# Retiming the value-row transposes and dense-key steps, ordering TensorE stages by kind within each half tick, and a third transposed-weight buffer in the stick-breaking pipeline

A Trainium2 kernel in raw Bass, reviewed for correctness before it was run.

## The reference

~~~python
import math
import jax
import jax.numpy as jnp
from jax import lax
import numpy as np
D_MODEL = 1024
BATCH = 1
SEQ = 512
DEPTH = 1
DEC_BATCH = 8
DEC_SEQ = 1
PAST_LEN = 2048
PAGE_SIZE = 128
HEAD_DIM = 64
CONV_W = D_MODEL // 2
CONV_K = 3
SB_HEADS = D_MODEL // 128
SB_W = SB_HEADS * HEAD_DIM
SB_BLOCK = 128
SB_BIAS_INIT = -6.0
DIL_GROUPS = ((128, 1), (512, 4), (2048, 16))
DIL_HEADS_PER_GROUP = D_MODEL // 256
DIL_HEADS = DIL_HEADS_PER_GROUP * len(DIL_GROUPS)
DIL_W = DIL_HEADS * HEAD_DIM
DIL_OUT = DIL_HEADS_PER_GROUP * HEAD_DIM
DIL_SPAN = 128
D_FF = 4 * D_MODEL
REL_BUCKETS = 32
REL_MAX_EXACT = 16
REL_MAX_DIST = 2048
N_BRANCH = 3
RMS_EPS = 1e-6
SPLIT_SIZES = (CONV_W,) * 3 + (SB_W,) * 3 + (DIL_W,) * 3 + (D_MODEL,) * N_BRANCH
N_IN = sum(SPLIT_SIZES)
SPLIT_POINTS = tuple(int(s) for s in np.cumsum(SPLIT_SIZES)[:-1])
kernel_name = "hybrid_conv_stickbreak_dilated_decoder_step"
def rmsnorm(x, g):
    xf = x.astype(jnp.float32)
    xf = xf * lax.rsqrt(jnp.mean(xf * xf, axis=-1, keepdims=True) + RMS_EPS)
    return (xf * g.astype(jnp.float32)).astype(x.dtype)
def rel_bucket(dist):
    n = jnp.maximum(dist, 0)
    nf = jnp.maximum(n, 1).astype(jnp.float32)
    large = REL_MAX_EXACT + (jnp.log(nf / REL_MAX_EXACT) / math.log(REL_MAX_DIST / REL_MAX_EXACT)
                             * (REL_BUCKETS - REL_MAX_EXACT)).astype(jnp.int32)
    large = jnp.minimum(large, REL_BUCKETS - 1)
    return jnp.where(n < REL_MAX_EXACT, n, large)
def in_projection(h, norm_g, w_in, b_gate):
    xn = rmsnorm(h, norm_g)
    parts = jnp.split(xn @ w_in, SPLIT_POINTS, axis=-1)
    gates = tuple(jax.nn.sigmoid(parts[9 + i] + b_gate[i]) for i in range(N_BRANCH))
    return parts[0:3], parts[3:6], parts[6:9], gates
def conv_mixer(parts, prev_rows, conv_w, w_branch):
    gate_b, gate_c, h_in = parts
    u = gate_c * h_in
    t = u.shape[1]
    u_ext = jnp.concatenate([prev_rows.astype(u.dtype), u], axis=1)
    y = u_ext[:, 0:t] * conv_w[0]
    for i in range(1, CONV_K):
        y = y + u_ext[:, i:i + t] * conv_w[i]
    return (gate_b * y) @ w_branch, u_ext[:, t:]
def sb_block(q, k, v, q_pos, k_pos, b_sb):
    z = (jnp.einsum('bqhd,bkhd->bhqk', q, k).astype(jnp.float32) * (HEAD_DIM ** -0.5)
         + b_sb.astype(jnp.float32)[None, :, None, None])
    valid = k_pos[None, :] < q_pos[:, None]
    log_keep = jnp.where(valid, jax.nn.log_sigmoid(-z), 0.0)
    after = lax.cumsum(log_keep, axis=3, reverse=True) - log_keep
    a = jnp.where(valid, jnp.exp(jax.nn.log_sigmoid(z) + after), 0.0)
    return jnp.einsum('bhqk,bkhd->bqhd', a.astype(v.dtype), v)
def sb_attention(q, k, v, q_pos, k_pos, b_sb):
    b, t, h, dh = q.shape
    bq = min(SB_BLOCK, t)
    nb = t // bq
    qb = q.reshape(b, nb, bq, h, dh).transpose(1, 0, 2, 3, 4)
    pb = q_pos.reshape(nb, bq)
    o = lax.map(lambda xs: sb_block(xs[0], k, v, xs[1], k_pos, b_sb), (qb, pb))
    return o.transpose(1, 0, 2, 3, 4).reshape(b, t, h, dh)
def dilated_prompt_group(q, k, v, bias_tab, dil):
    b, s, h, dh = q.shape
    L = s // dil
    nb = -(-L // DIL_SPAN)
    lp = nb * DIL_SPAN
    bn = b * dil
    def sub(a):
        return a.reshape(b, L, dil, h, dh).transpose(0, 2, 1, 3, 4).reshape(bn, L, h, dh)
    qs = jnp.pad(sub(q), ((0, 0), (0, lp - L), (0, 0), (0, 0))).reshape(bn, nb, DIL_SPAN, h, dh)
    def key_blocks(a):
        ap = jnp.pad(sub(a), ((0, 0), (DIL_SPAN, lp - L), (0, 0), (0, 0)))
        prev = ap[:, :lp].reshape(bn, nb, DIL_SPAN, h, dh)
        cur = ap[:, DIL_SPAN:].reshape(bn, nb, DIL_SPAN, h, dh)
        return jnp.concatenate([prev, cur], axis=2)
    kb, vb = key_blocks(k), key_blocks(v)
    qi = jnp.arange(DIL_SPAN)[:, None]
    ki = jnp.arange(2 * DIL_SPAN)[None, :]
    dist = DIL_SPAN + qi - ki
    key_idx = jnp.arange(nb)[:, None, None] * DIL_SPAN + ki[None] - DIL_SPAN
    valid = (dist >= 0) & (dist <= DIL_SPAN) & (key_idx >= 0)
    bias = bias_tab[rel_bucket(dist * dil)].astype(jnp.float32).transpose(2, 0, 1)
    logits = jnp.einsum('nbqhd,nbkhd->nbhqk', qs, kb).astype(jnp.float32) * (HEAD_DIM ** -0.5) + bias
    logits = jnp.where(valid[None, :, None], logits, -jnp.inf)
    lse = jax.nn.logsumexp(logits, axis=-1)
    p = jnp.exp(logits - lse[..., None])
    o = jnp.einsum('nbhqk,nbkhd->nbqhd', p.astype(v.dtype), vb)
    o = o.reshape(bn, lp, h, dh)[:, :L].reshape(b, dil, L, h, dh).transpose(0, 2, 1, 3, 4).reshape(b, s, h, dh)
    lse = lse.transpose(0, 1, 3, 2).reshape(bn, lp, h)[:, :L].reshape(b, dil, L, h).transpose(0, 2, 1, 3).reshape(b, s, h)
    return o, lse
def dilated_sample_group(q, k_new, v_new, k_buf, v_buf, bias_tab, dil, window):
    t = q.shape[1]
    lb = k_buf.shape[1]
    kk = jnp.concatenate([k_buf, k_new], axis=1)
    vv = jnp.concatenate([v_buf, v_new], axis=1)
    steps = jnp.arange(DIL_SPAN + 1)
    idx = lb + jnp.arange(t)[:, None] - steps[None, :] * dil
    valid = idx >= 0
    idx_c = jnp.maximum(idx, 0)
    kg = kk[:, idx_c]
    vg = vv[:, idx_c]
    bias = bias_tab[rel_bucket(steps * dil)].astype(jnp.float32).T
    logits = jnp.einsum('bthd,btjhd->bhtj', q, kg).astype(jnp.float32) * (HEAD_DIM ** -0.5) + bias[:, None, :]
    logits = jnp.where(valid[None, None], logits, -jnp.inf)
    lse = jax.nn.logsumexp(logits, axis=-1)
    p = jnp.exp(logits - lse[..., None])
    o = jnp.einsum('bhtj,btjhd->bthd', p.astype(vg.dtype), vg)
    keep = min(window, kk.shape[1])
    return o, lse.transpose(0, 2, 1), kk[:, kk.shape[1] - keep:], vv[:, vv.shape[1] - keep:]
def combine_groups(outs, lses, dtype):
    w = jax.nn.softmax(jnp.stack(lses, axis=0), axis=0)
    o = jnp.sum(w[..., None] * jnp.stack(outs, axis=0).astype(jnp.float32), axis=0)
    return o.astype(dtype)
def merge_and_mlp(h, gates, y_a, y_b, y_c, w_out, norm_mlp_g, w_up, w_down):
    mixed = gates[0] * y_a + gates[1] * y_b + gates[2] * y_c
    h = h + mixed @ w_out
    hn = rmsnorm(h, norm_mlp_g)
    return h + jnp.square(jax.nn.relu(hn @ w_up)) @ w_down
def gather_pages(pool, page_table):
    g = pool[page_table]
    return g.reshape(g.shape[0], g.shape[1] * g.shape[2], g.shape[3], g.shape[4])
def layer_prompt(h, p, rel_bias):
    (norm_mix_g, w_in, b_gate, conv_w, w_br_conv, w_br_sb, b_sb, w_br_dil,
     w_out, norm_mlp_g, w_up, w_down) = p
    bsz, s, _ = h.shape
    conv_parts, sb_parts, dil_parts, gates = in_projection(h, norm_mix_g, w_in, b_gate)
    zeros = jnp.zeros((bsz, CONV_K - 1, CONV_W), h.dtype)
    y_a, conv_rows = conv_mixer(conv_parts, zeros, conv_w, w_br_conv)
    q, k, v = (a.reshape(bsz, s, SB_HEADS, HEAD_DIM) for a in sb_parts)
    pos = jnp.arange(s)
    y_b = sb_attention(q, k, v, pos, pos, b_sb).reshape(bsz, s, SB_W) @ w_br_sb
    qd, kd, vd = (a.reshape(bsz, s, DIL_HEADS, HEAD_DIM) for a in dil_parts)
    outs, lses, win_k, win_v = [], [], [], []
    for g, (window, dil) in enumerate(DIL_GROUPS):
        heads = slice(g * DIL_HEADS_PER_GROUP, (g + 1) * DIL_HEADS_PER_GROUP)
        o, lse = dilated_prompt_group(qd[:, :, heads], kd[:, :, heads], vd[:, :, heads], rel_bias[:, heads], dil)
        outs.append(o)
        lses.append(lse)
        keep = min(window, s)
        win_k.append(kd[:, s - keep:, heads])
        win_v.append(vd[:, s - keep:, heads])
    y_c = combine_groups(outs, lses, h.dtype).reshape(bsz, s, DIL_OUT) @ w_br_dil
    h = merge_and_mlp(h, gates, y_a, y_b, y_c, w_out, norm_mlp_g, w_up, w_down)
    return h, k, v, win_k, win_v, conv_rows
def layer_sample(h, p, rel_bias, pool_k, pool_v, page_table, win_k, win_v, conv_state):
    (norm_mix_g, w_in, b_gate, conv_w, w_br_conv, w_br_sb, b_sb, w_br_dil,
     w_out, norm_mlp_g, w_up, w_down) = p
    bsz, t, _ = h.shape
    conv_parts, sb_parts, dil_parts, gates = in_projection(h, norm_mix_g, w_in, b_gate)
    y_a, conv_rows = conv_mixer(conv_parts, conv_state, conv_w, w_br_conv)
    q, k, v = (a.reshape(bsz, t, SB_HEADS, HEAD_DIM) for a in sb_parts)
    k_all = jnp.concatenate([gather_pages(pool_k, page_table).astype(k.dtype), k], axis=1)
    v_all = jnp.concatenate([gather_pages(pool_v, page_table).astype(v.dtype), v], axis=1)
    past = k_all.shape[1] - t
    k_pos = jnp.arange(past + t)
    q_pos = past + jnp.arange(t)
    y_b = sb_attention(q, k_all, v_all, q_pos, k_pos, b_sb).reshape(bsz, t, SB_W) @ w_br_sb
    qd, kd, vd = (a.reshape(bsz, t, DIL_HEADS, HEAD_DIM) for a in dil_parts)
    outs, lses, new_k, new_v = [], [], [], []
    for g, (window, dil) in enumerate(DIL_GROUPS):
        heads = slice(g * DIL_HEADS_PER_GROUP, (g + 1) * DIL_HEADS_PER_GROUP)
        o, lse, kb, vb = dilated_sample_group(qd[:, :, heads], kd[:, :, heads], vd[:, :, heads],
                                              win_k[g].astype(kd.dtype), win_v[g].astype(vd.dtype),
                                              rel_bias[:, heads], dil, window)
        outs.append(o)
        lses.append(lse)
        new_k.append(kb)
        new_v.append(vb)
    y_c = combine_groups(outs, lses, h.dtype).reshape(bsz, t, DIL_OUT) @ w_br_dil
    h = merge_and_mlp(h, gates, y_a, y_b, y_c, w_out, norm_mlp_g, w_up, w_down)
    return h, k, v, new_k, new_v, conv_rows
def setup_inputs(seed: int = 0) -> dict:
    key = jax.random.key(seed)
    keys = iter(jax.random.split(key, 32))
    f32 = jnp.float32
    def normal(shape, scale):
        return jax.random.normal(next(keys), shape, f32) * scale
    n_pages = PAST_LEN // PAGE_SIZE
    n_used = DEC_BATCH * n_pages
    n_pool = n_used + (n_used + 3) // 4
    wl = [min(w, PAST_LEN) for w, _ in DIL_GROUPS]
    hg = DIL_HEADS_PER_GROUP
    return {
        'x_prompt': normal((BATCH, SEQ, D_MODEL), 1.0),
        'x_sample': normal((DEC_BATCH, DEC_SEQ, D_MODEL), 1.0),
        'cache_sb_k': normal((DEPTH, n_pool, PAGE_SIZE, SB_HEADS, HEAD_DIM), 1.0),
        'cache_sb_v': normal((DEPTH, n_pool, PAGE_SIZE, SB_HEADS, HEAD_DIM), 1.0),
        'cache_win128_k': normal((DEPTH, DEC_BATCH, wl[0], hg, HEAD_DIM), 1.0),
        'cache_win128_v': normal((DEPTH, DEC_BATCH, wl[0], hg, HEAD_DIM), 1.0),
        'cache_win512_k': normal((DEPTH, DEC_BATCH, wl[1], hg, HEAD_DIM), 1.0),
        'cache_win512_v': normal((DEPTH, DEC_BATCH, wl[1], hg, HEAD_DIM), 1.0),
        'cache_win2048_k': normal((DEPTH, DEC_BATCH, wl[2], hg, HEAD_DIM), 1.0),
        'cache_win2048_v': normal((DEPTH, DEC_BATCH, wl[2], hg, HEAD_DIM), 1.0),
        'state_conv': normal((DEPTH, DEC_BATCH, CONV_K - 1, CONV_W), 1.0),
        'page_table': jax.random.permutation(next(keys), n_pool)[:n_used].reshape(DEC_BATCH, n_pages).astype(jnp.int32),
        'norm_mix_g': 1.0 + normal((DEPTH, D_MODEL), 0.02),
        'w_in': normal((DEPTH, D_MODEL, N_IN), D_MODEL ** -0.5),
        'b_gate': normal((DEPTH, N_BRANCH, D_MODEL), 0.1),
        'conv_w': normal((DEPTH, CONV_K, CONV_W), CONV_K ** -0.5),
        'w_branch_conv': normal((DEPTH, CONV_W, D_MODEL), CONV_W ** -0.5),
        'w_branch_sb': normal((DEPTH, SB_W, D_MODEL), SB_W ** -0.5),
        'b_sb': SB_BIAS_INIT + normal((DEPTH, SB_HEADS), 0.1),
        'w_branch_dil': normal((DEPTH, DIL_OUT, D_MODEL), DIL_OUT ** -0.5),
        'w_out': normal((DEPTH, D_MODEL, D_MODEL), D_MODEL ** -0.5),
        'norm_mlp_g': 1.0 + normal((DEPTH, D_MODEL), 0.02),
        'w_mlp_up': normal((DEPTH, D_MODEL, D_FF), D_MODEL ** -0.5),
        'w_mlp_down': normal((DEPTH, D_FF, D_MODEL), D_FF ** -0.5),
        'rel_bias': normal((REL_BUCKETS, DIL_HEADS), 0.2),
        'norm_final_g': 1.0 + normal((D_MODEL,), 0.02),
    }
def reference(x_prompt, x_sample, cache_sb_k, cache_sb_v, cache_win128_k, cache_win128_v,
              cache_win512_k, cache_win512_v, cache_win2048_k, cache_win2048_v, state_conv,
              page_table, norm_mix_g, w_in, b_gate, conv_w, w_branch_conv, w_branch_sb, b_sb,
              w_branch_dil, w_out, norm_mlp_g, w_mlp_up, w_mlp_down, rel_bias, norm_final_g):
    params = (norm_mix_g, w_in, b_gate, conv_w, w_branch_conv, w_branch_sb, b_sb, w_branch_dil,
              w_out, norm_mlp_g, w_mlp_up, w_mlp_down)
    win_k_cache = (cache_win128_k, cache_win512_k, cache_win2048_k)
    win_v_cache = (cache_win128_v, cache_win512_v, cache_win2048_v)
    n_groups = len(DIL_GROUPS)
    h_p, h_s = x_prompt, x_sample
    sbk_p, sbv_p, sbk_s, sbv_s, conv_p, conv_s = [], [], [], [], [], []
    wk_p = [[] for _ in range(n_groups)]
    wv_p = [[] for _ in range(n_groups)]
    wk_s = [[] for _ in range(n_groups)]
    wv_s = [[] for _ in range(n_groups)]
    for l in range(DEPTH):
        p = tuple(a[l] for a in params)
        h_p, k, v, wk, wv, cr = layer_prompt(h_p, p, rel_bias)
        sbk_p.append(k)
        sbv_p.append(v)
        conv_p.append(cr)
        for g in range(n_groups):
            wk_p[g].append(wk[g])
            wv_p[g].append(wv[g])
        h_s, k, v, wk, wv, cr = layer_sample(h_s, p, rel_bias, cache_sb_k[l], cache_sb_v[l], page_table,
                                             tuple(c[l] for c in win_k_cache),
                                             tuple(c[l] for c in win_v_cache), state_conv[l])
        sbk_s.append(k)
        sbv_s.append(v)
        conv_s.append(cr)
        for g in range(n_groups):
            wk_s[g].append(wk[g])
            wv_s[g].append(wv[g])
    y_prompt = rmsnorm(h_p, norm_final_g)
    y_sample = rmsnorm(h_s, norm_final_g)
    sb_k_prompt = jnp.stack(sbk_p, axis=0)
    sb_v_prompt = jnp.stack(sbv_p, axis=0)
    sb_k_sample = jnp.stack(sbk_s, axis=0)
    sb_v_sample = jnp.stack(sbv_s, axis=0)
    win128_k_prompt = jnp.stack(wk_p[0], axis=0)
    win128_v_prompt = jnp.stack(wv_p[0], axis=0)
    win512_k_prompt = jnp.stack(wk_p[1], axis=0)
    win512_v_prompt = jnp.stack(wv_p[1], axis=0)
    win2048_k_prompt = jnp.stack(wk_p[2], axis=0)
    win2048_v_prompt = jnp.stack(wv_p[2], axis=0)
    win128_k_sample = jnp.stack(wk_s[0], axis=0)
    win128_v_sample = jnp.stack(wv_s[0], axis=0)
    win512_k_sample = jnp.stack(wk_s[1], axis=0)
    win512_v_sample = jnp.stack(wv_s[1], axis=0)
    win2048_k_sample = jnp.stack(wk_s[2], axis=0)
    win2048_v_sample = jnp.stack(wv_s[2], axis=0)
    conv_prompt = jnp.stack(conv_p, axis=0)
    conv_sample = jnp.stack(conv_s, axis=0)
    return (y_prompt, y_sample, sb_k_prompt, sb_v_prompt, sb_k_sample, sb_v_sample,
            win128_k_prompt, win128_v_prompt, win512_k_prompt, win512_v_prompt,
            win2048_k_prompt, win2048_v_prompt, win128_k_sample, win128_v_sample,
            win512_k_sample, win512_v_sample, win2048_k_sample, win2048_v_sample,
            conv_prompt, conv_sample)
_drawn_inputs = setup_inputs
def setup_inputs(seed=0):
    import zlib
    import numpy as np
    out = dict(_drawn_inputs(seed))
    spreads = {}
    factors = {'b_gate': 2.854,
     'b_sb': 8.0,
     'norm_mlp_g': 3.251,
     'rel_bias': 4.056,
     'norm_final_g': 2.791}
    for name, (base, spread) in spreads.items():
        noise = np.random.default_rng([zlib.crc32(name.encode()), seed]).standard_normal(out[name].shape)
        drawn = base * np.exp(spread * noise) if base else spread * noise
        out[name] = jnp.asarray(drawn.astype(out[name].dtype))
    for name, factor in factors.items():
        out[name] = (out[name] * factor).astype(out[name].dtype)
    return out
~~~

## The kernel before

This version passed the check below.

Parts that the change does not touch are left out, as marked.

~~~python
import math
from contextlib import ExitStack
import numpy as np
import concourse.bass as bass
from concourse import mybir
F32 = mybir.dt.float32
F32R = mybir.dt.float32r
BF16 = mybir.dt.bfloat16
I32 = mybir.dt.int32
ALU = mybir.AluOpType
ACT = mybir.ActivationFunctionType
AX = mybir.AxisListType
P = 128
D = 1024
S = 512
NB = 8
TOK = S + NB
HALF = TOK // 2
KC = D // P
HD = 64
SBH = 8
DIL = ((128, 1), (512, 4), (2048, 16))
NG = 3
GH = 4
PAGES = 16
QB = S // P
SCALE = HD ** -0.5
EPS = 1e-6
MASK = -1e30
DFF = 4096
BW = 512
SQ, SK, SV = 12, 16, 20
DQ, DK, DV = 24, 30, 36
CB, CC, CH = 0, 4, 8
GA = 42
# ... lines 36 to 66 left out
QUARTERS = 4
QT = DFF // P // QUARTERS
UNITS = make_units()
NUNITS = len(UNITS)
U_MLP = next(u for u, unit in enumerate(UNITS) if unit["kind"] == "up")
U_END = NUNITS - KC
TICKS = []
# ... lines 74 to 80 left out
NT = len(TICKS)
FIRST_TICK, LAST_TICK, AT = {}, {}, {}
# ... lines 83 to 88 left out
GATE_TICK = at("g0", 0, 0)
TANH = {}
# ... lines 91 to 93 left out
BRANCH_TICK = at("yc", 0, 0)
OUT_TICK = at("out", 0, 0)
UP_TICK = at("up", 0, 0)
END_TICK = FIRST_TICK[U_END]
Y_TICK = END_TICK + KC + 3
Y_PARTS = (((0, 4), (4, 4)), ((0, 3), (3, 3), (6, 2)))
GBANKS = 3
RING = [f"G{i}" for i in range(GBANKS)]
BANK, PREV = [], []
_last = {}
FIRST, LEAD = 4, 3
# ... lines 105 to 109 left out
LO = []
# ... lines 111 to 115 left out
SPLIT_AFTER, LOAD_AT = {}, {}
for _u in range(3, NUNITS):
    SPLIT_AFTER.setdefault(LAST_TICK[_u - 2] if _u < U_END else END_TICK - 4 + _u - U_END, []).append(_u)
WR = 3
MR = 8
# ... lines 121 to 123 left out
LSTEPS = GH // 2 * 2 * QB
LRING = 4
NCH = 4
KVS = 4
KV = []
# ... lines 129 to 133 left out
    KV.append(("sk", _g, 0))
for _bq in range(2):
    for _pg in range(PAGES):
        KV.append(("v", _bq, _pg))
for _g in range(NG):
    KV.append(("sv", _g, 0))
KV_FILL = []
_n = [0] * KVS
for _i, _l in enumerate(KV):
    _n[_i % KVS] += 64 if _l[0] in ("k", "v") else 16
    KV_FILL.append((_i % KVS, _n[_i % KVS]))
NK = 2 * NCH * 4
KV_SK = NK
KV_V = NK + NG
KV_SV = KV_V + 2 * PAGES
PSEQ = []
for _n_ in range(QB * SBH):
    if _n_ in (0, 6, 16, 24):
        PSEQ.append(("d", len([1 for s in PSEQ if s[0] == "d"])))
    PSEQ.append(("p", _n_))
M_OF = {step: m for m, step in enumerate(PSEQ)}
DK_TICK = (10, 13, 15, 18, 21, 23, 25, 26, 29, 31, 34, 36, 39, 42, 44, 46)
def make_plan():
    plan = [[] for _ in range(2 * NT)]
    def add(tick, stage, n=0):
        plan[int(2 * tick) + 1].append((stage, n))
    t_kv = {}
    add(at("sq", 3) + 0.5, "qz")
    for i, t in enumerate(DK_TICK):
        add(t, "dk", i)
        t_kv[2 * i] = t_kv[2 * i + 1] = t
    add(at("dq", 5) + 1, "qd_zero")
    add(at("dk", 5) + 0.5, "qd")
    s_t = max(t + 1.0, at("dk", 5) + 1.5)
    for g in range(NG):
        add(s_t + g, "s_k", g)
        t_kv[KV_SK + g] = s_t + g
    add(s_t + 2.5, "s_self")
    add(s_t + 3, "s_log")
    add(s_t + 4, "s_soft")
    for i in range(QB):
        add(at("sv", 3) + 1.5 + i, "sv_rows", i)
    s0 = 20
    for m, (what, n) in enumerate(PSEQ):
        t = s0 + m
        if what == "p" and n % 2 == 0:
            add(t, "p_scores", n)
        add(t + 0.5, "p_weights", m)
        add(t + 1, "p_scan", m)
        add(t + 2, "p_exp", m)
        add(t + 3, "p_turn", m)
        if what == "p" and n % 2:
            add(t + 4, "p_sum", n // 2)
    p_end = s0 + len(PSEQ) + 4
    for g in range(NG):
        for r in range(2):
            add(at("dv", 2 * g + 1) + 1.5 + r, "dv_rows", 2 * g + r)
    add(at("dv", 5) + 1, "dvs")
    v0 = s_t + 4.5
    for i in range(2 * PAGES):
        t = int(v0 + 1.15 * i + 1.5 * (i // PAGES))
        add(t, "v_sum", i)
        t_kv[KV_V + i] = t
        if i % PAGES == PAGES - 1:
            add(t + 0.5, "v_out", i // PAGES)
            add(t + 2, "v_red", i // PAGES)
    v_end = t
    add(at("dv", 5) + 4.5, "s_turn")
    add(at("dv", 5) + 5.5, "s_vd")
    for g in range(NG):
        t = v_end + 1.5 + g
        add(t, "s_v", g)
        t_kv[KV_SV + g] = t
    add(t + 0.5, "s_vself")
    add(t + 1, "s_vout")
    add(t + 2.5, "s_red")
    l0 = max(p_end + 1, at("dv", 5) + 2)
    add(l0 - 3, "bias_load")
    for m in range(LSTEPS):
        add(l0 + m, "l_scores", m)
        add(l0 + m + 1, "l_weights", m)
        add(l0 + m + 3, "l_sum", m)
        if m % QB == QB - 1:
            add(l0 + m + 3, "l_out", m // QB)
        add(l0 + m + 2, "l_turn", m)
    t = l0 + LSTEPS
    add(t + 1, "l_stat", 0)
    add(t + 2, "l_power")
    add(t + 2, "l_stat", 1)
    add(t + 4, "l_mul", 0)
    add(t + 5, "l_mul", 1)
    l_end = max(t + 6, v_end + 6, at("cb", 3) + 2)
    for n, t in enumerate((l_end - 0.5, l_end, max(l_end, v_end + 6) + 1)):
        add(t, "branch_split", n)
    add(BRANCH_TICK + 4, "x_again")
    for i in range(KVS, len(KV)):
        add(t_kv[i - KVS], "kv_load", i)
    return plan
PLAN = make_plan()
USES = {"S0": [], "S1": [], "TR": [], "OU": [], "Z": []}
SPOT = {}
def use(bank, *key):
    SPOT[key] = (bank, len(USES[bank]))
    USES[bank].append(key)
use("TR", "x_var", 0)
use("OU", "x_var", 1)
for _k in range(2 * NT):
    for _stage, _n in PLAN[_k]:
        if _stage == "p_scores":
            for _e in range(2):
                use(f"S{_e}", _stage, _n + _e)
        elif _stage in ("l_scores", "l_stat", "l_mul"):
            for _e in range(2):
                use(f"S{_e}", _stage, _n, _e)
        elif _stage in ("sv_rows", "dv_rows", "p_turn", "l_turn", "v_red", "s_turn", "s_vd", "s_red"):
            use("TR", _stage, _n)
        elif _stage == "l_sum":
            if _n % QB == 0:
                use("OU", "l_sum", _n // QB)
        elif _stage == "p_sum" and _n % (SBH // 2) == 0:
            use("OU", "p_sum", _n // (SBH // 2))
for _key in [("d", 0), ("d", 1), ("d", 2), ("d", 3), ("s_k", 0), ("v", 0), ("v", 1), ("s_v", 0)]:
    use("Z", *_key)
CV = {}
# ... lines 258 to 262 left out
NCV = _n
def decoder_step(nc, x, o):
    ctx = ExitStack()
    with ctx:
        def sem(name):
            return ctx.enter_context(nc.semaphore(name))
        def psum(name, dt=F32):
            return ctx.enter_context(nc.psum_tensor(name, [P, 512], dt))
# ... lines 271 to 289 left out
        R = c0 + 736 + 512
# ... lines 291 to 294 left out
        def vec(name):
            c, n = CV[name]
            return cvec[:, c:c + n]
        gmix, gmlp, gfin, bsb, bcol = vec("gmix"), vec("gmlp"), vec("gfin"), vec("bsb"), vec("bcol")
        bgate = vec("bgate").rearrange("p (b k) -> p b k", b=3)
        convw = vec("convw").rearrange("p (r t) -> p r t", r=3)
        stT = vec("st").rearrange("p (t b k) -> p t b k", t=4, b=NB)
        dmask, sel4, sel8 = vec("dmask"), vec("sel4"), vec("sel8")
        smask, eps = vec("smask"), vec("eps")
        xraw = place("xraw", [P, KC, TOK], R + 12928)
        xacc = place("xacc", [P, TOK], R + 17088)
        xsq = place("xsq", [P, 2, TOK], R + 17608)
        third = place("third", [P, 2, KC, P], R + 32544, F32R)
        xvar = place("xvar", [P, 2, TOK], R + 20208)
        sqT = place("sqT", [P, 4, TOK], R)
        skT = place("skT", [P, 4, TOK], R + 2080)
        svT = place("svT", [P, 4, TOK], R + 4160)
        sv_tok = place("sv_tok", [P, QB, 512], R + 7280)
        pz = place("pz", [P, 2, 512], R + 9360)
        psp = place("psp", [P, 2, 512], R + 10384)
        pw = place("pw", [P, 2, 512], R + 11408)
        pT = [place("pT0", [P, 512], R + 12432), place("pT1", [P, 512], c0 + 736)]
        dqT = place("dqT", [P, 6, TOK], R + 12944)
        dkT = place("dkT", [P, 6, TOK], R + 16064)
        dvT = place("dvT", [P, 6, TOK], R + 4160)
        dv_tok = place("dv_tok", [P, QB, 768], R + 19184)
        bias = place("bias", [P, GH, BW], R)
        lT = place("lT", [P, 2, 512], R + 2048)
        o_sub = place("o_sub", [P, GH // 2, S], R + 3072)
        lstat = place("lstat", [P, 2, 2, QB, GH], R + 4096)
        lg = place("lg", [P, LRING, 2, 256], R + 9360)
        share = place("share", [P, 4, S], R + 9360)
        kv = place("kv", [P, KVS, 2048], R + 22256)
        qz = place("qz", [P, NB, 4, 32], R + 30448)
        wT = place("wT", [P, PAGES * 64 + 24], R + 31496)
        o_sbT = place("o_sbT", [P, 4, TOK], R + 32544)
        o_dT = place("o_dT", [P, 2, TOK], R + 34624)
        qd = place("qd", [P, NG, NB, 2, GH * NB], R + 19184)
        oM = place("oM", [P, 512], R + 11920)
        spT = place("spT", [P, NG * P], R + 12432)
        spself = place("spself", [P, P], c0 + 736)
        vd = place("vd", [P, 256], c0 + 736 + P)
        dvs = place("dvs", [P, 2, NG, NB], R + 12816)
# ... lines 338 to 419 left out
        def split(u):
            on_dve, n = LO[u]
            return (w_lo_dve if on_dve else w_lo), n
        def open_bank(pe, *key):
            name, n = SPOT[key]
            if n:
                pe.wait_ge(read[name], n)
            return bank[name]
        def await_bank(eng, *key):
            name, n = SPOT[key]
            eng.wait_ge(written[name], n + 1)
            return bank[name]
        def await_taken(eng, *key):
            name, n = SPOT[key]
            eng.wait_ge(read[name], n + 1)
        def of(sems, *key):
            return sems[SPOT[key][0]]
        def l_step(m):
# ... lines 438 to 449 left out
        def _(sp):
# ... lines 451 to 495 left out
            def bias_load(_):
                await_bank(sp, "p_scores", QB * SBH - 1)
                sp.wait_ge(sk_out, 16)
                sp.wait_ge(qz_made, 2)
# ... lines 500 to 579 left out
        def _(act):
# ... lines 581 to 619 left out
            def gate(k, g, t, h):
# ... lines 621 to 623 left out
                part = tg[t % 4][:, g, half(h)]
                nc.scalar.activation(part, part, ACT.Tanh, scale=0.5, bias=bgate[:, g, t:t + 1]).then_inc(tanh_made, 1)
            def qz_fill(_):
                act.wait_ge(qz_zero, 3)
# ... lines 628 to 717 left out
            def l_turn(m):
                cols = 2 * P * l_step(m)[3]
                copy(lT[:, m % 2, 0:cols], await_bank(act, "l_turn", m)[:, 0:cols]).then_inc(read["TR"], 1)
            def l_out(n):
                jp, sub = n // 2, n % 2
                src = await_bank(act, "l_sum", n)
                if sub:
                    copy(in_order(o_sub[:, jp, :]), by_residue(src[:, :])).then_inc(read["OU"], 1)
                else:
                    copy(o_dT[:, jp, 0:S], src[:, :]).then_inc(read["OU"], 1)
            def l_powers(_):
                act.wait_ge(l_less, 1)
                nc.scalar.activation(share[0:GH, 0:2, :], share[0:GH, 0:2, :], ACT.Exp).then_inc(l_power, 1)
            def s_soft(_):
                act.wait_ge(s_log_made, 1)
                nc.scalar.activation(slog[:], slog[:], ACT.Exp, bias=scol[:, 0:1],
                                     accum_out=scol[:, 1:2]).then_inc(s_exp_made, 1)
            def s_turn(_):
                src = await_bank(act, "s_turn", 0)
                link(copy(spT[:], src[:, 0:NG * P]))
                copy(spself[0:24, :], src[0:24, NG * P:512]).then_inc(read["TR"], 1)
            def s_vd(_):
                copy(vd[0:24, :], await_bank(act, "s_vd", 0)[0:24, 0:256]).then_inc(read["TR"], 1)
            def s_red(_):
                src = await_bank(act, "s_red", 0)
                copy(o_dT[:, :, S:TOK].rearrange("p t (q j) -> p q t j", q=2),
                     src[:, 0:16].rearrange("p (q t j) -> p q t j", q=2, t=2)).then_inc(read["TR"], 1)
            def branch_split(n):
                if n == 0:
                    await_bank(act, "l_sum", GH - 1)
                    act.wait_ge(kv_used, len(KV))
                    act.wait_ge(dk_out, 16)
                    act.wait_ge(cb_made, 8)
                if n == 1:
                    await_taken(act, "p_sum", QB - 1)
                    await_taken(act, "v_red", 1)
                if n == 2:
# ... lines 755 to 828 left out
        def _(dve):
# ... lines 830 to 849 left out
            def x_sum(kc):
                dve.wait_ge(xsq_made, kc + 1)
                if kc == 0:
                    nc.vector.tensor_copy(xacc[:], xsq[:, 0, :]).then_inc(xacc_made, 1)
                else:
                    dve.wait_ge(xacc_made, kc)
# ... lines 856 to 863 left out
            for h in range(2):
                src = await_bank(dve, "x_var", h)
                dve.wait_ge(xln_made, h + 1)
                nc.vector.tensor_scalar(xvar[:, 0, half(h)], src[:, 0:HALF], 1.0 / D, EPS, ALU.mult,
                                        ALU.add).then_inc(of(read, "x_var", h), 1)
            for h in range(2):
                dve.wait_ge(xroot_made, h + 1)
                link(polish(rstd[:, half(h)], xvar[:, 0, half(h)], xvar[:, 1, half(h)]))
            nc.vector.tensor_scalar(bgate[:], bgate[:], 0.5, None, ALU.mult).then_inc(bgate_made, 1)
            plain = dict(sq=sqT, sk=skT, sv=svT, dq=dqT, dk=dkT, dv=dvT)
            def take(k):
# ... lines 875 to 878 left out
                if kind in plain:
                    if kind == "dv" and tile == 0 and h == 0:
                        dve.wait_ge(sv_out, 16)
                        await_bank(dve, "sv_rows", QB - 1)
                    dve.wait_ge(made, k + 1)
                    if kind in ("dq", "dk", "dv") and tile >= 2:
# ... lines 885 to 916 left out
                elif kind in ("g0", "g1", "g2"):
                    if k == GATE_TICK:
                        dve.wait_ge(dv_out, 16)
                        await_bank(dve, "dv_rows", 2 * NG - 1)
                        dve.wait_ge(dvs_made, 1)
                    if kind == "g0" and tile == 2 and h == 0:
                        dve.wait_ge(l_made, LSTEPS)
                    if kind == "g0" and tile == 3 and h == 0:
                        await_bank(dve, "l_sum", GH - 1)
                        dve.wait_ge(l_done, 2)
                    if kind == "g0" and tile >= 4 and h == 0:
# ... lines 928 to 986 left out
            def y_sum(n):
# ... lines 988 to 991 left out
                if n % KC == 0:
                    nc.vector.tensor_copy(part, ysq[:, n % 2]).then_inc(yacc_made, 1)
                else:
                    dve.wait_ge(yacc_made, n - n // KC)
                    tt(part, part, ysq[:, n % 2], ALU.add).then_inc(yacc_made, 1)
            def y_root(h):
                dve.wait_ge(yln_made, h + 1)
# ... lines 999 to 1007 left out
            def convolve(tile):
                if tile == 0:
                    await_bank(dve, "p_sum", QB - 1)
                seq = convu[:, tile % 2, :]
                y = convy[:, tile, :]
# ... lines 1013 to 1015 left out
                link(stt(y[:, 0:S], seq[:, 0:S], w0, y[:, 0:S], ALU.mult, ALU.add))
                link(stt(y[:, S:TOK], stT[:, tile, :, 1], w1, y[:, S:TOK], ALU.mult, ALU.add))
                link(nc.vector.tensor_copy(utail[:, tile, :], seq[:, S:2 + TOK]))
                stt(y[:, S:TOK], stT[:, tile, :, 0], w0, y[:, S:TOK], ALU.mult, ALU.add).then_inc(conv_made, 1)
            def p_scan(m):
                what, n = PSEQ[m]
                keys = slice(0, P * (n // SBH + 1)) if what == "p" else slice(0, 512)
                z, l, w_ = pz[:, m % 2, keys], psp[:, m % 2, keys], pw[:, m % 2, keys]
                dve.wait_ge(p_lnmade, m + 1)
                if m >= 2:
                    await_bank(dve, "p_turn", m - 2)
                link(stt(l, z, 0.0, l, ALU.max, ALU.add))
                carry = 0.0 if what == "p" or n == 0 else dcar[:, 0:1]
                link(nc.vector.tensor_tensor_scan(w_[:, ::-1], l[:, ::-1], l[:, ::-1], carry, ALU.add, ALU.bypass))
                if what == "d":
                    link(nc.vector.tensor_copy(dcar[:], w_[:, 0:1]))
                tt(w_, w_, z, ALU.subtract).then_inc(p_wmade, 1)
            def p_turn(m):
                what, n = PSEQ[m]
                if what == "p":
                    cols = P * (n // SBH + 1)
                    nc.vector.tensor_copy(pT[n % 2][:, 0:cols], await_bank(dve, "p_turn", m)[:, 0:cols]).then_inc(read["TR"], 1)
            def l_scores(m):
                jp, sub, i, blocks = l_step(m)
                n, end = P * blocks, BW if sub else 256
                if m == 0:
                    await_bank(dve, "p_sum", QB - 1)
                    dve.wait_ge(bias_in, 16)
                if m >= LRING:
                    await_bank(dve, "l_turn", m - LRING)
                logits = lg[:, m % LRING, :, 0:n]
                for e in range(2):
                    src = await_bank(dve, "l_scores", m, e)
                    stt(logits[:, e, :], src[:, 0:n], SCALE, bias[:, 2 * jp + e, end - n:end],
                        ALU.mult, ALU.add).then_inc(of(read, "l_scores", m, e), 1)
                for e in range(2):
                    await_taken(dve, "l_scores", m, e)
                nc.vector.tensor_reduce(lstat[:, 0, sub, i, 2 * jp:2 * jp + 2], logits, AX.X, ALU.max,
                                        negate=True).then_inc(l_made, 1)
            def l_stat(kind):
                own, sub, both = share[0:GH, 0, :], share[0:GH, 1, :], share[0:GH, 0:2, :]
                low, more = share[0:GH, 2, :], share[0:GH, 3, :]
                srcs = [await_bank(dve, "l_stat", kind, n)[0:GH, :] for n in range(2)]
                if kind == 0:
                    await_bank(dve, "l_turn", LSTEPS - 1)
                    nc.vector.tensor_copy(own, srcs[0]).then_inc(of(read, "l_stat", 0, 0), 1)
                    nc.vector.tensor_copy(in_order(sub), by_residue(srcs[1])).then_inc(of(read, "l_stat", 0, 1), 1)
                    for n in range(2):
                        await_taken(dve, "l_stat", 0, n)
                    link(tt(low, own, sub, ALU.min))
                    tt(both, low.unsqueeze(1).to_broadcast([GH, 2, S]), both, ALU.subtract).then_inc(l_less, 1)
                else:
                    dve.wait_ge(l_power, 1)
                    tt(low, srcs[0], own, ALU.mult).then_inc(of(read, "l_stat", 1, 0), 1)
                    tt(in_order(more), by_residue(srcs[1]), in_order(sub), ALU.mult).then_inc(of(read, "l_stat", 1, 1), 1)
                    for n in range(2):
                        await_taken(dve, "l_stat", 1, n)
# ... lines 1073 to 1075 left out
            def l_mul(jp):
                parts = (o_dT[:, jp, 0:S], o_sub[:, jp, :])
                for sub in range(2):
                    await_taken(dve, "l_sum", 2 * jp + sub)
                    src = await_bank(dve, "l_mul", jp, sub)
                    tt(parts[sub], parts[sub], src[:, :], ALU.mult).then_inc(of(read, "l_mul", jp, sub), 1)
                for sub in range(2):
                    await_taken(dve, "l_mul", jp, sub)
                tt(parts[0], parts[0], parts[1], ALU.add).then_inc(l_done, 1)
            def v_out(bq):
                dve.wait_ge(kv_used, KV_V + PAGES * (bq + 1))
                if bq == 0:
                    await_bank(dve, "p_sum", QB - 1)
                else:
                    await_bank(dve, "v_red", bq - 1)
                src = bank[SPOT["v", bq][0]]
                tt(oM[:].rearrange("p (h d) -> p h d", h=SBH), src[:, :].rearrange("p (h d) -> p h d", h=SBH),
                   dmask.unsqueeze(2).to_broadcast([P, SBH, HD]), ALU.mult).then_inc(oM_made, 1)
                dve.wait_ge(oM_made, bq + 1)
                nc.vector.memset(scol[:, 7:8], 0.0).then_inc(of(read, "v", bq), 1)
            def s_log(_):
                dve.wait_ge(s_raw_made, 1)
# ... lines 1098 to 1107 left out
                dve.wait_ge(s_log_made, 1)
                nc.vector.memset(scol[:, 3:4], 0.0).then_inc(of(read, "s_k", 0), 1)
            def s_soft(_):
                dve.wait_ge(s_exp_made, 1)
# ... lines 1112 to 1115 left out
            def s_vout(_):
# ... lines 1117 to 1119 left out
                tt(oM[:].rearrange("p (h d) -> p h d", h=8), src[:, :].rearrange("p (h d) -> p h d", h=8),
                   smask.unsqueeze(2).to_broadcast([P, 8, HD]), ALU.mult).then_inc(oM_made, 1)
            def branch_split(n):
                src, t, w_ = ((convy, 0, 4), (o_sbT, 4, 4), (o_dT, 8, 2))[n]
                dve.wait_ge(bin_hi, n + 1)
                tt(binl[:, t:t + w_, :], src[:], binh[:, t:t + w_, :].bitcast(F32), ALU.subtract).then_inc(bin_lo, 1)
            def h_gain(t):
                if t >= 2:
                    dve.wait_ge(hn_hi, t - 1)
                dve.wait_ge(dve_took, at("out", t) + 1)
                nc.vector.tensor_scalar(hn[:, t % 2, :], hT[:, t, :], gmlp[:, t:t + 1], None, ALU.mult).then_inc(hn_made, 1)
            def h_sum(t):
                dve.wait_ge(h2_made, t + 1)
                if t == 0:
                    nc.vector.tensor_copy(hacc[:], h2[:]).then_inc(hacc_made, 1)
                else:
                    dve.wait_ge(hacc_made, t)
# ... lines 1137 to 1171 left out
        def _(pe):
# ... lines 1173 to 1176 left out
            def first_ticks():
# ... lines 1178 to 1193 left out
                for h in range(2):
                    dst = open_bank(pe, "x_var", h)
                    mm(dst[:, 0:HALF], ones[:], xacc[:, half(h)], True, True).then_inc(of(written, "x_var", h), 1)
            def project(k, part):
                u, (kind, k0, nkc, what, tile), h, last = TICKS[k]
                act_h, act_l, a0 = source[what]
                if part == 0:
# ... lines 1201 to 1205 left out
                    elif k >= UP_TICK:
                        pe.wait_ge(read[BANK[k]], len(USES[BANK[k]]))
                    if kind in ("ya", "yb", "yc"):
                        pe.wait_ge(bin_lo, 1 + ("ya", "yb", "yc").index(kind))
# ... lines 1210 to 1224 left out
            def tokens(i):
                return slice(P * i, P * i + P)
            def rows_of(stage, n, srcs):
                dst = open_bank(pe, stage, n)
                for t, src in enumerate(srcs):
                    ins = turn(dst[:, P * t:P * t + P], src)
                ins.then_inc(of(written, stage, n), 1)
            def sv_rows(i):
                pe.wait_ge(dve_took, at("sv", 3) + 1)
                rows_of("sv_rows", i, [svT[:, t, tokens(i)] for t in range(4)])
            def dv_rows(n):
                g, r = n // 2, n % 2
                pe.wait_ge(dve_took, at("dv", 2 * g + 1) + 1)
                rows_of("dv_rows", n, [dvT[:, 2 * g + t, tokens(i)] for i in (2 * r, 2 * r + 1) for t in range(2)])
            def dk(i):
                ci, bb = i // 4, i % 4
                if i == 0:
# ... lines 1242 to 1253 left out
                ins.then_inc(kv_used, 2)
            def p_scores(n):
                i = n // SBH
                keys = P * (i + 1)
# ... lines 1258 to 1262 left out
                    mm(dst[e][:, 0:keys], sqT[rows, t, P * i:P * i + P], skT[rows, t, 0:keys], True, False)
                for e in range(2):
                    mm(dst[e][:, keys - P:keys], identb[:], maskb[:], False,
                       True).then_inc(of(written, "p_scores", n + e), 1)
            def p_turn(m):
                what, n = PSEQ[m]
                pe.wait_ge(p_amade, m + 1)
                dst = open_bank(pe, "p_turn", m)
                for b in range(n // SBH + 1 if what == "p" else 4):
                    ins = turn(dst[:, P * b:P * b + P], pw[:, m % 2, P * b:P * b + P])
                ins.then_inc(written["TR"], 1)
            def p_sum(r):
                i, t = r // (SBH // 2), r % (SBH // 2)
                for e in range(2):
                    await_taken(pe, "p_turn", M_OF["p", 2 * r + e])
                await_taken(pe, "sv_rows", i)
                dst = open_bank(pe, "p_sum", i) if t == 0 else bank["OU"]
                for b in range(i + 1):
                    for e in range(2):
                        c = P * t + HD * e
                        ins = mm(dst[HD * e:HD * e + HD, P * t:P * t + P], sv_tok[:, b, c:c + HD],
                                 pT[e][:, P * b:P * b + P], b == 0, b == i, tile_position=(0, HD * e))
                if t == SBH // 2 - 1:
                    ins.then_inc(written["OU"], 1)
            def v_sum(n):
                bq, pg = n // PAGES, n % PAGES
                i = KV_V + n
                if pg == 0:
                    open_bank(pe, "v", bq)
                    await_taken(pe, "p_turn", M_OF["d", NCH - 1])
                out = bank[SPOT["v", bq][0]]
                pe.wait_ge(kv_in[KV_FILL[i][0]], KV_FILL[i][1])
                for j in range(4):
                    c = 64 * pg + 8 * (4 * bq + j)
                    ins = mm(out[32 * j:32 * j + 32, :], wT[:, c:c + 32], kv[:, i % KVS, 512 * j:512 * j + 512],
                             pg == 0, pg == PAGES - 1, tile_position=(0, 32 * j))
                ins.then_inc(kv_used, 1)
            def v_red(bq):
                pe.wait_ge(oM_made, bq + 1)
                dst = open_bank(pe, "v_red", bq)
                for t in range(4):
                    ins = mm(dst[:, 4 * t:4 * t + 4], oM[:, P * t:P * t + P], sel4, True, True)
                ins.then_inc(written["TR"], 1)
            def s_k(g):
                i = KV_SK + g
                if g == 0:
# ... lines 1309 to 1320 left out
                ins.then_inc(kv_used, 1)
            def s_self(_):
                out = bank[SPOT["s_k", 0][0]]
                pe.wait_ge(dve_took, at("dk", 5) + 1)
                for g in range(NG):
                    for t in range(2):
# ... lines 1327 to 1329 left out
                ins.then_inc(s_raw_made, 1)
            def s_turn(_):
                pe.wait_ge(s_soft_made, 1)
                dst = open_bank(pe, "s_turn", 0)
                for g in range(NG):
                    turn(dst[:, P * g:P * g + P], slog[:, g, 0:P])
                turn(dst[0:24, NG * P:512], sself[:].rearrange("p g n -> p (g n)")).then_inc(written["TR"], 1)
            def s_vd(_):
                pe.wait_ge(dvs_made, 1)
                dst = open_bank(pe, "s_vd", 0)
                for t in range(2):
                    ins = turn(dst[0:24, P * t:P * t + P], dvs[:, t].rearrange("p g b -> p (g b)"))
                ins.then_inc(written["TR"], 1)
            def s_v(g):
                i = KV_SV + g
                if g == 0:
                    open_bank(pe, "s_v", 0)
                    await_taken(pe, "s_vd", 0)
                out = bank[SPOT["s_v", 0][0]]
                pe.wait_ge(kv_in[KV_FILL[i][0]], KV_FILL[i][1])
# ... lines 1350 to 1355 left out
                ins.then_inc(kv_used, 1)
            def s_vself(_):
                out = bank[SPOT["s_v", 0][0]]
                for bq in range(2):
# ... lines 1360 to 1363 left out
            def s_red(_):
                pe.wait_ge(oM_made, 3)
                dst = open_bank(pe, "s_red", 0)
                for bq in range(2):
                    for t in range(2):
                        c = 256 * bq + P * t
                        ins = mm(dst[:, 8 * bq + 4 * t:8 * bq + 4 * t + 4], oM[:, c:c + P], sel4, True, True)
                ins.then_inc(written["TR"], 1)
            def l_scores(m):
                jp, sub, i, blocks = l_step(m)
                if m == 0:
                    pe.wait_ge(dve_took, at("dk", 5) + 1)
                dst = [open_bank(pe, "l_scores", m, e) for e in range(2)]
                queries = slice(P * i, P * i + P)
                keys = queries if sub else slice(P * (i + 1 - blocks), P * i + P)
                for n in range(2 if sub else 1):
                    for e in range(2):
                        t, rows = head(GH * (sub + n) + 2 * jp + e)
                        out = dst[e][:, P * n:P * n + P] if sub else dst[e][:, 0:P * blocks]
                        ins = mm(out, dqT[rows, t, queries], dkT[rows, t, keys], True, True)
                        if n == sub:
                            ins.then_inc(of(written, "l_scores", m, e), 1)
            def l_turn(m):
                blocks = l_step(m)[3]
                pe.wait_ge(l_pmade, 2 * m + 2)
                dst = open_bank(pe, "l_turn", m)
                for e in range(2):
                    for b in range(blocks):
                        c = P * (blocks * e + b)
                        ins = turn(dst[:, c:c + P], lg[:, m % LRING, e, P * b:P * b + P])
                ins.then_inc(written["TR"], 1)
            def l_sum(m):
                jp, sub, i, blocks = l_step(m)
                if m == 0:
                    for n in range(2 * NG):
                        await_taken(pe, "dv_rows", n)
                if m % QB == 0:
                    open_bank(pe, "l_sum", m // QB)
                await_taken(pe, "l_turn", m)
                for b in range(blocks):
                    g, rows = (1 + b, i) if sub else (0, i + 1 - blocks + b)
                    for e in range(2):
                        d0 = 256 * g + HD * (2 * jp + e)
                        c = P * (blocks * e + b)
                        ins = mm(bank["OU"][HD * e:HD * e + HD, P * i:P * i + P], dv_tok[:, rows, d0:d0 + HD],
                                 lT[:, m % 2, c:c + P], b == 0, b == blocks - 1, tile_position=(0, HD * e))
                if m % QB == QB - 1:
                    ins.then_inc(written["OU"], 1)
            def l_stat(kind):
                if kind == 0:
                    pe.wait_ge(l_made, LSTEPS)
                else:
                    pe.wait_ge(l_pmade, 2 * LSTEPS)
                for sub in range(2):
                    dst = open_bank(pe, "l_stat", kind, sub)
                    for i in range(QB):
# ... lines 1420 to 1428 left out
                                 share[0:GH, sub, :], True, True, tile_position=(0, HD * e))
                    ins.then_inc(of(written, "l_mul", jp, sub), 1)
            stages = dict(sv_rows=sv_rows, dv_rows=dv_rows, dk=dk, p_scores=p_scores, p_turn=p_turn, p_sum=p_sum,
                          v_sum=v_sum, v_red=v_red, s_k=s_k, s_self=s_self, s_turn=s_turn, s_vd=s_vd, s_v=s_v,
                          s_vself=s_vself, s_red=s_red, l_scores=l_scores, l_turn=l_turn, l_sum=l_sum, l_stat=l_stat, l_mul=l_mul)
            def mlp_sum(_):
                pe.wait_ge(hacc_made, KC)
                for h, name in enumerate(("TR", "OU")):
                    pe.wait_ge(read[name], len(USES[name]))
                    mm(bank[name][:, 0:HALF], ones[:], hacc[:, half(h)], True, True).then_inc(hsum_made, 1)
            def y_total(h):
                out = bank[("TR", "OU")[h]][:, 0:HALF]
                pe.wait_ge(hvar_made, h + 1)
                pe.wait_ge(yacc_made, (KC - 1) * (h + 1))
                mm(out, ones[:], yacc[:, half(h)], True, False)
                pe.wait_ge(ysq_made, KC * (h + 1))
                mm(out, ones[:], ysq[:, (KC - 1) % 2], False, True).then_inc(ysum_made, 1)
            first_ticks()
            for k in range(FIRST, NT):
                for part in range(2):
                    project(k, part)
                    for stage, n in PLAN[2 * k + part]:
                        if stage in stages:
                            stages[stage](n)
                if k == UP_TICK:
                    mlp_sum(0)
                if k == Y_TICK - 1:
                    y_total(0)
            y_total(1)
def bucket(dist):
    n = np.maximum(dist, 0)
    nf = np.maximum(n, 1).astype(np.float32)
    large = 16 + (np.log(nf / np.float32(16)) / np.float32(math.log(2048 / 16)) * np.float32(16)).astype(np.int32)
    return np.where(n < 16, n, np.minimum(large, 31))
def tiles_of(w, n_tiles):
    k = w.shape[0] // P
    return w.reshape(k, P, n_tiles, P).transpose(2, 1, 0, 3)
def prompt_bias(rel_bias):
    out = np.full((P, GH, BW), MASK, np.float32)
    row, col = np.arange(P)[:, None], np.arange(P)[None, :]
    near = P + row - np.arange(2 * P)[None, :]
    for g, c, dist in ((0, 0, near), (1, 2 * P, 4 * (row - col)), (2, 3 * P, 4 * (row - col))):
        dil = DIL[g][1]
# ... lines 1472 to 1476 left out
def sample_bias(rel_bias):
# ... lines 1478 to 1482 left out
    return np.tile(out.reshape(NB * GH, NG, P + 1), (4, 1, 1))
def column_vectors(inputs):
# ... lines 1485 to 1494 left out
    put("bcol", np.tile(inputs["b_sb"][0], P // SBH)[:, None])
# ... lines 1496 to 1561 left out
def kernel(**inputs):
# ... lines 1563 to 1566 left out
    for name, a in layouts({n: np.asarray(v) for n, v in inputs.items()}).items():
        a = np.ascontiguousarray(a)
        arrays[f"in_{name}_dram"] = a
        x[name] = nc.dram_tensor(f"in_{name}_dram", a.shape, mybir.dt.from_np(a.dtype), kind="ExternalInput").ap()
    for name, shape in output_shapes().items():
        o[name] = nc.dram_tensor(f"out_{name}_dram", shape, F32, kind="ExternalOutput").ap()
# ... lines 1573 to 1576 left out
~~~

## The change

The change groups TensorE work inside each half tick largely by the way it uses the array: transposes and the other stages not listed in `ARRAY_PARTS` first, then weighted sums, scores and the four-way column work. Transposes may now run ahead of a `p_sum` in the same half tick, so the transposed weights rotate over three buffers instead of two. The dilated value-row transposes move behind the last `dv` projection, the first `l_sum` waits only for the rows its section uses, and `s_turn`, `s_vd` and two `dk` ticks shift to make room.

~~~diff
--- before.py
+++ after.py
@@ -151,9 +151,9 @@
     if _n_ in (0, 6, 16, 24):
         PSEQ.append(("d", len([1 for s in PSEQ if s[0] == "d"])))
     PSEQ.append(("p", _n_))
 M_OF = {step: m for m, step in enumerate(PSEQ)}
-DK_TICK = (10, 13, 15, 18, 21, 23, 25, 26, 29, 31, 34, 36, 39, 42, 44, 46)
+DK_TICK = (10, 13, 15, 18, 21, 23, 25, 26, 30, 32, 34, 36, 39, 42, 44, 46)
 def make_plan():
     plan = [[] for _ in range(2 * NT)]
     def add(tick, stage, n=0):
         plan[int(2 * tick) + 1].append((stage, n))
@@ -186,9 +186,9 @@
             add(t + 4, "p_sum", n // 2)
     p_end = s0 + len(PSEQ) + 4
     for g in range(NG):
         for r in range(2):
-            add(at("dv", 2 * g + 1) + 1.5 + r, "dv_rows", 2 * g + r)
+            add(at("dv", 5) + 1.5 + 2 * g + r, "dv_rows", 2 * g + r)
     add(at("dv", 5) + 1, "dvs")
     v0 = s_t + 4.5
     for i in range(2 * PAGES):
         t = int(v0 + 1.15 * i + 1.5 * (i // PAGES))
@@ -197,10 +197,10 @@
         if i % PAGES == PAGES - 1:
             add(t + 0.5, "v_out", i // PAGES)
             add(t + 2, "v_red", i // PAGES)
     v_end = t
-    add(at("dv", 5) + 4.5, "s_turn")
-    add(at("dv", 5) + 5.5, "s_vd")
+    add(at("dv", 5) + 7.5, "s_turn")
+    add(at("dv", 5) + 8.5, "s_vd")
     for g in range(NG):
         t = v_end + 1.5 + g
         add(t, "s_v", g)
         t_kv[KV_SV + g] = t
@@ -229,8 +229,11 @@
     for i in range(KVS, len(KV)):
         add(t_kv[i - KVS], "kv_load", i)
     return plan
 PLAN = make_plan()
+ARRAY_PARTS = dict(p_sum=1, l_sum=1, p_scores=2, l_scores=2, dk=3, v_sum=3, s_k=3, s_self=3, s_v=3, s_vself=3)
+def tensor_order(stage):
+    return ARRAY_PARTS.get(stage[0], 0)
 USES = {"S0": [], "S1": [], "TR": [], "OU": [], "Z": []}
 SPOT = {}
 def use(bank, *key):
     SPOT[key] = (bank, len(USES[bank]))
@@ -312,9 +315,9 @@
         sv_tok = place("sv_tok", [P, QB, 512], R + 7280)
         pz = place("pz", [P, 2, 512], R + 9360)
         psp = place("psp", [P, 2, 512], R + 10384)
         pw = place("pw", [P, 2, 512], R + 11408)
-        pT = [place("pT0", [P, 512], R + 12432), place("pT1", [P, 512], c0 + 736)]
+        pT = [place("pT0", [P, 512], R + 12432), place("pT1", [P, 512], c0 + 736), place("pT2", [P, 512], R + 11920)]
         dqT = place("dqT", [P, 6, TOK], R + 12944)
         dkT = place("dkT", [P, 6, TOK], R + 16064)
         dvT = place("dvT", [P, 6, TOK], R + 4160)
         dv_tok = place("dv_tok", [P, QB, 768], R + 19184)
@@ -1033,9 +1036,9 @@
             def p_turn(m):
                 what, n = PSEQ[m]
                 if what == "p":
                     cols = P * (n // SBH + 1)
-                    nc.vector.tensor_copy(pT[n % 2][:, 0:cols], await_bank(dve, "p_turn", m)[:, 0:cols]).then_inc(read["TR"], 1)
+                    nc.vector.tensor_copy(pT[n % 3][:, 0:cols], await_bank(dve, "p_turn", m)[:, 0:cols]).then_inc(read["TR"], 1)
             def l_scores(m):
                 jp, sub, i, blocks = l_step(m)
                 n, end = P * blocks, BW if sub else 256
                 if m == 0:
@@ -1280,9 +1283,9 @@
                 for b in range(i + 1):
                     for e in range(2):
                         c = P * t + HD * e
                         ins = mm(dst[HD * e:HD * e + HD, P * t:P * t + P], sv_tok[:, b, c:c + HD],
-                                 pT[e][:, P * b:P * b + P], b == 0, b == i, tile_position=(0, HD * e))
+                                 pT[(2 * r + e) % 3][:, P * b:P * b + P], b == 0, b == i, tile_position=(0, HD * e))
                 if t == SBH // 2 - 1:
                     ins.then_inc(written["OU"], 1)
             def v_sum(n):
                 bq, pg = n // PAGES, n % PAGES
@@ -1393,10 +1396,10 @@
                         ins = turn(dst[:, c:c + P], lg[:, m % LRING, e, P * b:P * b + P])
                 ins.then_inc(written["TR"], 1)
             def l_sum(m):
                 jp, sub, i, blocks = l_step(m)
-                if m == 0:
-                    for n in range(2 * NG):
+                if m % QB == 0:
+                    for n in range(2 * NG if m else 2):
                         await_taken(pe, "dv_rows", n)
                 if m % QB == 0:
                     open_bank(pe, "l_sum", m // QB)
                 await_taken(pe, "l_turn", m)
@@ -1446,9 +1449,9 @@
             first_ticks()
             for k in range(FIRST, NT):
                 for part in range(2):
                     project(k, part)
-                    for stage, n in PLAN[2 * k + part]:
+                    for stage, n in sorted(PLAN[2 * k + part], key=tensor_order):
                         if stage in stages:
                             stages[stage](n)
                 if k == UP_TICK:
                     mlp_sum(0)
~~~

## The check

The check is the build for the chip, then a run in the instruction-level simulator with its race detector on. The run must end, and the outputs must be finite and agree with the reference within bounds. The ways it can end:

A. it passes
B. a data race: two accesses to the same memory (SBUF, PSUM or DRAM) that nothing orders, a PSUM bank conflict among them
C. a semaphore race: a wait that different increments can meet, or an increment or clear that is not ordered with a wait and can change what the wait sees
D. deadlock or hang: instructions wait on each other for ever, whether the build finds the cycle, the simulator stops, or the run times out
E. NaN or inf turns up in an output or on the way
F. wrong values: finite, but they differ from the reference by more than the check allows
G. a read of memory that was never written or still holds another tile's data, or an access out of bounds
H. the build refuses the kernel: no space, an operand or instruction that the hardware rules do not allow, or a check of the builder such as low-precision accumulation
I. the chip stops the program with an error

## The review, before the run

**Placement of the third buffer (highest risk).** The `place` offsets count fp32 columns: `xraw` is 8·520 = 4160 wide and runs from R+12928 to `xacc` at R+17088. `pw` is `[P, 2, 512]` at R+11408, so it covers R+11408 to R+12432, where `pT0` starts. The new `place("pT2", [P, 512], R + 11920)` is therefore exactly `pw[:, 1, :]`. `oM` has the same address, but it is first written in `v_out`, behind `await_bank(dve, "p_sum", QB - 1)`. `pT2` is live while `pw` is in use.

**Trace, s0 = 20.** PSEQ is d0, p0–p5, d1, p6 and on, so p2 is m=3, p3 is m=4, p4 is m=5, p5 is m=6 and d1 is m=7. Odd m uses `pw[:, 1]`.
- Tick 26: DVE `p_turn(3)` writes `pT[2]`, columns 0:128. In plan order `p_scan(5)` follows in the same half tick. It waits only for `p_lnmade` and `await_bank(dve, "p_turn", m - 2)`, then rewrites `pw[:, 1, 0:128]`. The transposed weights of p2 are lost before `p_sum(1)` reads them at tick 28.
- Tick 28: the sorted TensorE order is `p_turn(5)`, then `p_sum(1)`, which reads `pT[2]`. DVE `p_scan(7)` needs TensorE only as far as `p_turn(5)`, then writes `pw[:, 1, 0:512]`. No semaphore from `p_sum(1)` reaches it, so a TensorE read and a DVE write of the same bytes are unordered.
- Tick 29: DVE `p_turn(6)` (p5, 5 % 3 = 2) writes `pw[:, 1, 0:128]`. It is released by TensorE's `p_turn(6)`, which waits for `p_amade` 7. That slot then holds step 7, which ACT is turning into weights in `p_exp(7)`, released by `p_wmade` 8. Neither engine waits for the other, so this is a second unordered pair.

The pattern returns wherever n % 3 == 2, and the values would be wrong even if nothing were reported. With the race detector on, the unordered accesses should stop the run before outputs are compared.

**Rotation of three, taken alone.** `p_sum(r)` reads `(2 * r + e) % 3`, matching the writer's `n % 3`. TensorE's `p_turn` for n=4 may now precede `p_sum(1)`, but it leads to `pT[1]`, while `p_sum(1)` uses 2 and 0. n=5 reuses `pT[2]` after TensorE's `p_turn(6)` at tick 29, one tick behind `p_sum(1)`. The count is right and only the address is wrong.

**Sorting against `SPOT`.** Bank numbers still come from unsorted `PLAN`. All TR stages have key 0, both OU stages key 1, both score stages key 2, and Z stages key 3. The sort is stable, so order within each class is kept. `l_stat` and `l_mul` (key 0) share S0/S1 with `l_scores` (key 2), but start after the last `l_scores`. Safe.

**Deadlock.** `p_turn(m)` at t+3 needs scores issued at t or earlier, and `dk` for each dense step still ends before its `p_weights`: ticks 18, 26, 36 and 46 against 20.5, 27.5, 38.5 and 47.5. No new cycle found.

**`dv_rows`.** The six transposes fall at `at("dv", 5)` + 1.5 to + 6.5. `l_sum(0)` at l0+3, with l0 ≥ dv5+2, waits for rows 0 and 1, all that the first section (group 0) uses. `l_sum(4)` at l0+7 waits for all six. Later `dv_rows` also keep off `qd`, which shares the start of `dv_tok`. Safe.

**`s_turn`, `s_vd`.** They move later and follow the new TR numbering; `spT` and `spself` reuse `pT0` and `pT1` only after the last `p_sum`. Safe.

**`lT`.** TensorE's `l_turn(m)` may precede `l_sum(m-1)`, but they use opposite halves of `lT`, and `l_sum(m-2)` is a tick earlier. Safe.

**Shapes, space, numerics.** The new buffer lies inside allocated columns, dtypes are unchanged, and overwritten values stay finite.

Least trusted: `place("pT2", [P, 512], R + 11920)`.

Chances: A 2%, B 84%, C 1%, D 2%, E 1%, F 8%, G 1%, H 1%, I 0%.
Forecast: B.

## The result

The version read memory that it had not written, or went out of bounds.

~~~text
RuntimeError: Attempt to read data for sbuf tensor pT2_82 (id: 39) accessed memory that's potentially conflicting with
  - pw_79 (line 276, 
~~~

## The repair

A later version passed the same check. Against the failing version:

~~~diff
--- before.py
+++ after.py
@@ -310,19 +310,19 @@
         third = place("third", [P, 2, KC, P], R + 32544, F32R)
         xvar = place("xvar", [P, 2, TOK], R + 20208)
         sqT = place("sqT", [P, 4, TOK], R)
         skT = place("skT", [P, 4, TOK], R + 2080)
         svT = place("svT", [P, 4, TOK], R + 4160)
         sv_tok = place("sv_tok", [P, QB, 512], R + 7280)
         pz = place("pz", [P, 2, 512], R + 9360)
         psp = place("psp", [P, 2, 512], R + 10384)
         pw = place("pw", [P, 2, 512], R + 11408)
-        pT = [place("pT0", [P, 512], R + 12432), place("pT1", [P, 512], c0 + 736), place("pT2", [P, 512], R + 11920)]
+        pT = [place("pT0", [P, 512], R + 12432), place("pT1", [P, 512], c0 + 736), place("pT2", [P, 512], R + 21248)]
         dqT = place("dqT", [P, 6, TOK], R + 12944)
         dkT = place("dkT", [P, 6, TOK], R + 16064)
         dvT = place("dvT", [P, 6, TOK], R + 4160)
         dv_tok = place("dv_tok", [P, QB, 768], R + 19184)
         bias = place("bias", [P, GH, BW], R)
         lT = place("lT", [P, 2, 512], R + 2048)
         o_sub = place("o_sub", [P, GH // 2, S], R + 3072)
         lstat = place("lstat", [P, 2, 2, QB, GH], R + 4096)
         lg = place("lg", [P, LRING, 2, 256], R + 9360)
~~~

## Why

**The shared bytes.** The fault is `place("pT2", [P, 512], R + 11920)`. `pw` is `[P, 2, 512]` at `R + 11408`, so `pw[:, 1, :]` begins at 11408 + 512 = 11920 and ends at 12432. The third transposed-weight buffer has exactly the bytes of the second half of `pw`. `pw` stays in use through the whole stick-breaking pipeline.

**The order of events.** `PSEQ` begins d0, p0 to p5, d1, so p2 is m = 3 and p4 is m = 5, both with `m % 2` equal to 1.

1. At tick 26 DVE `p_turn(3)` copies p2's transposed weights into `pT[2 % 3]`, columns 0:128.
2. `p_scan(5)` falls in the same half tick and comes later in `PLAN`. It writes `pw[:, 1, 0:128]`, all of the columns just filled. It waits for `p_lnmade` and for `await_bank(dve, "p_turn", m - 2)`, neither of which concerns the readers of `pT`.
3. At tick 28 the sorted order puts `p_turn(5)` before `p_sum(1)` on TensorE. `p_turn(5)` has `pe.wait_ge(p_amade, m + 1)`, so step 5's weights are complete in `pw[:, 1, 0:128]` by then.
4. `p_sum(1)` starts with e = 0 and reads `pT[(2 * r + e) % 3]`, which is `pT[2]`. This is the first read of that buffer, because `p_sum(0)` uses indices 0 and 1.

Its bytes now belong to `pw`. The tool says so: a read for `pT2_82` touches memory "potentially conflicting with" `pw_79`. The overwrite is ordered before the read through `p_amade` and TensorE program order, so this collision needs no luck of timing. If `p_scan(7)` has also run by then, the bytes are still `pw`'s.

**The repair.** One line changes: `pT2` moves to `R + 21248`, covering 21248 to 21760.
- `xvar` starts at R+20208 and is 2·520 columns wide, so it ends at exactly 21248.
- `qd` holds 3·8·2·32 = 1536 columns from R+19184 and ends at 20720.
- `kv` starts at 22256.
- Of the placements shown, the one that still overlaps and is written later is `dv_tok`, R+19184 to R+22256; lines 338 to 419 are left out. The new place falls in its token rows 2 and 3, which only odd `dv_rows` fill, the first of them at `at("dv", 5) + 2.5`.
- The last `p_sum` is at 20 + 35 + 4 = tick 59. If that `dv_rows` comes later on TensorE, its copy into `dv_tok` follows every read of `pT2`.

This is a cure. `p_scan` and `p_turn` no longer write each other's bytes, and the version with only this line changed passed the check.

The sort by `tensor_order`, the `DK_TICK` values, the moved `s_turn` and `s_vd`, and the split wait in `l_sum` stayed as they were, so none of them is enough to fail the check without the overlap. The sort does fix the order in step 3. The index `n % 3` and its partner in `p_sum` were right and needed no change. The moved `dv_rows` plays no part in the failure, but the new address may lean on it.

**Not settled.** The message is cut off and names no instruction. That `p_sum(1)` made the read follows from the code, assuming DVE takes the stages in `PLAN` order. The DVE loop, ACT's `p_exp` and the tick numbers behind `at` are in left-out lines. Whether the race detector would also have reported the later unordered pairs was not run.

## On a chip

It would do harm: `p_sum(1)` would multiply `sv_tok` by p4's untransposed weights, or by whatever a later step had left there, and give finite wrong attention sums, with later collisions depending on timing. This rests on the code's addresses and order, and on the Trainium skill's architecture page ("Trainium Architecture — The Big Picture"), which says engines run in parallel and that unsynchronised access to the same memory is a real hazard. No chip run is shown.

## The review in hindsight

The review named the right line, the exact overlap with `pw[:, 1, :]` and the right reader, but chose B where the result was G. Its first bullet already held the answer: "The transposed weights of p2 are lost before `p_sum(1)` reads them at tick 28."

It did not ask what the simulator does with a lost buffer. It went on to the pairs at ticks 28 and 29 and concluded that "the unordered accesses should stop the run before outputs are compared", without checking which event comes first.

The code shows the order. `p_turn(5)` carries `pe.wait_ge(p_amade, m + 1)` and the sort puts it before `p_sum(1)`, so step 5's write to `pw` is ordered ahead of the first read of `pT2`. Here the ordered overwrite is no race; it is a read of bytes that belong to another tensor, which the simulator refuses. The review gave G only 1%.

## What to carry to other kernels

When a buffer is added at a hand-computed address, work out its first and last column and list every named buffer in that range with its first write and last read. A rotation count that is correct does not help if one slot lies on live bytes. When two SBUF tensors share bytes, settle whether the overwrite is ordered before the next read: if it is, and that read is a matmul's as here, expect that pair to show as a read of another tensor's bytes rather than a race, though other accesses to the same bytes may still race.
